# A change to a kernel

A Trainium2 kernel in Tile. Each change is traced through the code before it is run; then its result is given, and at the end why.

## The inputs

From the reference program:

~~~python
D_MODEL = 1024
BATCH = 1
SEQ = 1024
DEPTH = 1
MEM_LEN = 256
N_MLSTM_HEADS = 4
MLSTM_HEAD_DIM = 128
MLSTM_WIDTH = N_MLSTM_HEADS * MLSTM_HEAD_DIM
CONV_WIDTH = 4
MLSTM_CHUNK = 128
N_DIFF_HEADS = 4
DIFF_QK_DIM = 64
DIFF_V_DIM = 2 * DIFF_QK_DIM
DIFF_WIDTH = N_DIFF_HEADS * DIFF_V_DIM
Q_BLOCK = 128
N_MEM_HEADS = 4
MEM_HEAD_DIM = 128
MEM_WIDTH = N_MEM_HEADS * MEM_HEAD_DIM
MIX_WIDTH = MLSTM_WIDTH + DIFF_WIDTH + MEM_WIDTH
IN_WIDTHS = (MLSTM_WIDTH, MLSTM_WIDTH, MLSTM_WIDTH,
             2 * N_DIFF_HEADS * DIFF_QK_DIM, 2 * N_DIFF_HEADS * DIFF_QK_DIM, DIFF_WIDTH, DIFF_WIDTH,
             MEM_WIDTH, MEM_WIDTH)
IN_WIDTH = 4608
NORM_EPS = 1e-6
kernel_name = 'hybrid_mlstm_diffattn_memxattn'
_first_inputs = setup_inputs
_narrow_inputs = setup_inputs
~~~

The reference program's inputs, by name, type and shape:

~~~text
x: float32 [1, 1024, 1024]
mem: float32 [1, 256, 1024]
norm_g: float32 [1, 1024]
w_in: float32 [1, 1024, 4608]
conv_w: float32 [1, 4, 512]
conv_b: float32 [1, 512]
wq_m: float32 [1, 4, 128, 128]
wk_m: float32 [1, 4, 128, 128]
wv_m: float32 [1, 4, 128, 128]
w_if: float32 [1, 1536, 8]
b_if: float32 [1, 8]
mnorm_g: float32 [1, 512]
skip_m: float32 [1, 512]
lam_q1: float32 [1, 64]
lam_k1: float32 [1, 64]
lam_q2: float32 [1, 64]
lam_k2: float32 [1, 64]
dnorm_g: float32 [1, 512]
mem_norm_g: float32 [1, 1024]
w_mem_kv: float32 [1, 1024, 1024]
w_out: float32 [1, 1536, 1024]
final_g: float32 [1024]
~~~

## The kernel

This version passes the check below.

~~~python
from contextlib import ExitStack
import concourse.bass as bass
import concourse.tile as tile
from concourse import mybir
from concourse.masks import make_identity
from concourse._compat import with_exitstack
F32 = mybir.dt.float32
F32R = mybir.dt.float32r
BF16 = mybir.dt.bfloat16
AF = mybir.ActivationFunctionType
ALU = mybir.AluOpType
AX = mybir.AxisListType
P = 128
S = 1024
D = 1024
NB = 8
H = 4
EPS = 1e-6
NEG = -1.0e30
LAM_INIT = 0.2
CS = float(P) ** -0.5
POOL_LO = ("wkm0", "wkm1")
BUFS = {"h": 16, "w": 8, "g": 7, "qk": 11, "vd": 4, "p": 4, "pT": 2, "od": 2}
WIDE = ("qk", "od")
C_XM, C_OM, C_ZM, C_QD, C_KD, C_VD, C_ZD, C_QC, C_ZC = [512 * i for i in range(9)]
@with_exitstack
def hybrid_layer(ctx: ExitStack, tc: tile.TileContext, x, mem, norm_g, w_in, conv_w, conv_b, wq_m, wk_m,
                 wv_m, w_if, b_if, mnorm_g, skip_m, lam_q1, lam_k1, lam_q2, lam_k2, dnorm_g, mem_norm_g,
                 w_mem_kv, w_out, final_g, out):
    nc = tc.nc
    act, dve, pool, pe = nc.scalar, nc.vector, nc.gpsimd, nc.tensor
    load = nc.sync.dma_start
    store = nc.sync.dma_start
    x, mem, w_in, w_mem_kv, w_out, out = x[0], mem[0], w_in[0], w_mem_kv[0], w_out[0], out[0]
    cst = ctx.enter_context(tc.tile_pool(name="cst", bufs=1))
    sm = ctx.enter_context(tc.tile_pool(name="sm", bufs=3))
    ps = ctx.enter_context(tc.tile_pool(name="ps", bufs=2, space=bass.MemoryType.PSUM))
    dr = ctx.enter_context(tc.tile_pool(name="dr", bufs=1, space=bass.MemoryType.DRAM))
    big = ctx.enter_context(tc.tile_pool(name="big", bufs=1))
    def slot(tag, name, dt=F32, n=1024):
        tile_ = big.tile([P, max(n, 1032) if tag in WIDE else n], dt, tag=tag, bufs=BUFS[tag], name=name)
        return tile_[:, :n] if tag in WIDE else tile_
    def half(name):
        return slot("g", name, n=512)
    def pj(name):
        return ps.tile([P, 512], F32, tag="pj", name=name)
    def po(name):
        return ps.tile([P, 512], F32, tag="o", name=name)
    def pbig(name):
        return ps.tile([P, 1024], F32, tag="s", name=name)
    act.preload_act_table_set("natural_log_exp_and_others")
    ident = cst.tile([P, P], F32, name="ident")
    make_identity(nc, ident)
    identb = cst.tile([P, P], BF16, name="identb")
    dve.tensor_copy(out=identb, in_=ident)
    maskb = cst.tile([P, P], BF16, name="maskb")
    dve.memset(maskb, 0.0)
    pool.affine_select(out=maskb, in_=maskb, pattern=[[-1, P]], compare_op=ALU.is_ge, fill=NEG, base=0,
                       channel_multiplier=1)
    mhalf = cst.tile([P, 8], F32, name="mhalf")
    dve.memset(mhalf, -0.5)
    def rsqrt_mean(dst, ssq, n, width, tag):
        t = sm.tile([P, 8], F32, tag="rs", name=f"rs_{tag}")
        dve.tensor_scalar(out=t[:, :width], in0=ssq, scalar1=1.0 / n, scalar2=EPS, op0=ALU.mult, op1=ALU.add)
        pool.tensor_tensor(out=dst, in0=t[:, :width], in1=mhalf[:, :width], op=ALU.pow)
    def split(dst_hi, dst_lo, src):
        act.activation(dst_hi, src, AF.Copy)
        dve.tensor_tensor(out=dst_lo, in0=src, in1=dst_hi.bitcast(F32), op=ALU.subtract)
    def split_w(hi, lo, raw, lo_eng=None):
        pool.tensor_scalar(out=hi, in0=raw, scalar1=1.0, scalar2=0.0, op0=ALU.mult, op1=ALU.add)
        (lo_eng or dve).tensor_tensor(out=lo, in0=raw, in1=hi.bitcast(F32), op=ALU.subtract)
    def sigmoid(dst, src, tmp):
        act.activation(tmp, src, AF.Exp, scale=-1.0)
        act.activation(tmp, tmp, AF.Ln, bias=1.0)
        act.activation(dst, tmp, AF.Exp, scale=-1.0)
    stream, raws = [], {}
    def plan_w(src, c0, tag, wide=False, wtag="w", rtag="w"):
        v = src.rearrange("(k p) c -> p k c", p=P)
        for g in range(2 if wide else 1):
            ap = v[:, 4 * g:4 * g + 4, c0:c0 + 256] if wide else v[:, :, c0:c0 + P]
            stream.append((f"{tag}{g}" if wide else tag, ap, 4 if wide else 8, wtag, rtag))
    for h in range(H):
        plan_w(w_mem_kv, h * P, f"wkm{h}")
    for cg in range(2):
        plan_w(w_mem_kv, 512 + 256 * cg, f"wvm{cg}", True, "qk")
    for h in range(H):
        plan_w(w_in, C_QC + h * P, f"wqc{h}")
        plan_w(w_in, C_ZC + h * P, f"wzc{h}")
    for cg in range(2):
        plan_w(w_in, C_VD + 256 * cg, f"wvd{cg}", True)
    for h in range(H):
        for c0, n_, hh in ((C_QD, "wqd", h), (C_KD, "wkd", h), (C_ZD, "wzd", h - 1)):
            if hh >= 0:
                plan_w(w_in, c0 + hh * P, f"{n_}{hh}")
    plan_w(w_in, C_OM, "wom0", True)
    plan_w(w_in, C_ZD + 3 * P, "wzd3")
    for h in range(H):
        plan_w(w_in, C_XM + h * P, f"wxm{h}")
    plan_w(w_in, C_OM + 256, "wom1", True)
    for h in range(H):
        plan_w(w_in, C_ZM + h * P, f"wzm{h}", False, "w", "w" if h < 3 else "vd")
    def fetch_w(n):
        while len(raws) < min(n, len(stream)):
            tag, ap, kk, _, rtag = stream[len(raws)]
            raw = raws[tag] = slot(rtag, f"{tag}r")
            load(out=raw.rearrange("p (k c) -> p k c", k=kk), in_=ap)
    def load_w(tag):
        i = [e[0] for e in stream].index(tag)
        fetch_w(i + 1 + (tag != "wzc1"))
        kk, wtag = stream[i][2:4]
        hi, lo = [slot(wtag, f"{tag}{part}", F32R) for part in range(2)]
        split_w(hi, lo, raws[tag], pool if tag in POOL_LO else None)
        return [v.rearrange("p (k c) -> p k c", k=kk) for v in (hi, lo)]
    def load_w256(tag):
        return [load_w(f"{tag}{g}") for g in range(2)]
    def hT_ap(t, k, part, c0, n):
        return hT[t, k // 2, part][:, k % 2, c0:c0 + n]
    def proj_T(w, t, tag):
        acc = pj(tag)
        n = 0
        for k in range(8):
            for wp, hp in ((0, 0), (0, 1), (1, 0)):
                pe.matmul(acc, lhsT=w[wp][:, k, :], rhs=hT_ap(t, k, hp, 0, 512), start=n == 0, stop=n == 23)
                n += 1
        return acc
    def proj_N(w2, b, tag):
        acc = pj(tag)[:, :256]
        n = 0
        for k in range(8):
            for hp, wp in ((0, 0), (0, 1), (1, 0)):
                pe.matmul(acc, lhsT=hT_ap(b // 4, k, hp, (b % 4) * P, P), rhs=w2[k // 4][wp][:, k % 4, :],
                          start=n == 0, stop=n == 23)
                n += 1
        return acc
    Y = dr.tile([NB, P, 8, P], F32, name="Yd")
    def store_y(kt, t, ap):
        store(out=Y[4 * t:4 * t + 4, :, kt, :].rearrange("b p s -> p b s"),
              in_=ap.rearrange("p (b s) -> p b s", b=4))
    def norm_transpose(src, blocks, g_, tag, sink):
        gbc, gsrc = g_
        for b in blocks:
            xt = slot("p", f"{tag}x{b}")
            load(out=xt, in_=src[b * P:(b + 1) * P, :])
            if b == 0 and gsrc is not None:
                load(out=gbc, in_=gsrc[0].partition_broadcast(P))
            xn = slot("pT", f"{tag}n{b}")
            ssq = sm.tile([P, 1], F32, tag="ssq", name=f"{tag}ssq{b}")
            act.activation(xn, xt, AF.Square, accum_out=ssq)
            rstd = sm.tile([P, 1], F32, tag="rstd", name=f"{tag}rstd{b}")
            rsqrt_mean(rstd, ssq, D, 1, f"{tag}{b}")
            dve.scalar_tensor_tensor(out=xn, in0=xt, scalar=rstd, in1=gbc, op0=ALU.mult, op1=ALU.mult)
            pt = pbig(f"{tag}pt{b}")
            for k in range(8):
                pe.transpose(out=pt[:, k * P:(k + 1) * P], in_=xn[:, k * P:(k + 1) * P], identity=ident)
            for k0, kk, dhi, dlo in sink(b):
                split(dhi, dlo, pt[:, k0 * P:(k0 + kk) * P].rearrange("p (k t) -> p k t", k=kk))
    mT = [[slot("vd", f"mT{g}{part}", F32R).rearrange("p (k m) -> p k m", k=4) for part in range(2)]
          for g in range(2)]
    hT = {}
    for t in range(2):
        for kp in range(4):
            for part in range(2):
                hT[t, kp, part] = slot("h", f"hT{t}{kp}{part}", F32R).rearrange("p (k t) -> p k t", k=2)
    def m_sink(b):
        return [[4 * g, 4] + [mT[g][part][:, :, b * P:(b + 1) * P] for part in range(2)] for g in range(2)]
    def x_sink(b):
        c = slice((b % 4) * P, (b % 4 + 1) * P)
        return [[2 * kp, 2] + [hT[b // 4, kp, part][:, :, c] for part in range(2)] for kp in range(4)]
    mgbc = slot("qk", "mgbc")
    gbc = slot("od", "gbc")
    norm_transpose(mem, range(2), (mgbc, mem_norm_g), "m", m_sink)
    kmh = slot("qk", "kmh", F32R).rearrange("p (h m) -> p h m", h=H)
    kml = slot("qk", "kml", F32R).rearrange("p (h m) -> p h m", h=H)
    vm = slot("qk", "vm").rearrange("p (b c) -> p b c", b=2)
    def km_head(h):
        w = load_w(f"wkm{h}")
        acc = pj(f"km{h}")[:, :256]
        n = 0
        for k in range(8):
            for wp, mp_ in ((0, 0), (0, 1), (1, 0)):
                pe.matmul(acc, lhsT=w[wp][:, k, :], rhs=mT[k // 4][mp_][:, k % 4, :], start=n == 0, stop=n == 23)
                n += 1
        split(kmh[:, h, :], kml[:, h, :], acc)
    def vm_cols(cg):
        w2 = load_w256(f"wvm{cg}")
        for b in range(2):
            acc = pj(f"vm{cg}{b}")[:, :256]
            n = 0
            for k in range(8):
                for mp_, wp in ((0, 0), (0, 1), (1, 0)):
                    pe.matmul(acc, lhsT=mT[k // 4][mp_][:, k % 4, b * P:(b + 1) * P],
                              rhs=w2[k // 4][wp][:, k % 4, :], start=n == 0, stop=n == 23)
                    n += 1
            act.activation(vm[:, b, cg * 256:(cg + 1) * 256], acc, AF.Copy)
    wcomb = cst.tile([P, 64], F32, name="wcomb")
    def gate_weights():
        wif = sm.tile([P, 12, 8], F32, tag="wif", bufs=1, name="wif")
        load(out=wif, in_=w_if[0].rearrange("(g p) c -> p g c", p=P))
        wsrc, wt = slot("p", "wsrc"), slot("pT", "wt")
        pc = po("wcp")
        for g, src in enumerate((wq_m, wk_m, wv_m)):
            half_ = slice((g % 2) * 512, (g % 2) * 512 + 512)
            raw, wT = wsrc[:, half_], wt[:, half_]
            load(out=raw.rearrange("p (h e) -> p h e", h=H), in_=src[0].rearrange("h d e -> d h e"))
            pt = po(f"wtp{g}")
            for h in range(H):
                pe.transpose(out=pt[:, h * P:(h + 1) * P], in_=raw[:, h * P:(h + 1) * P], identity=ident)
            act.activation(wT, pt, AF.Copy)
            if g == 1:
                for h in range(H):
                    for i in range(2):
                        pe.matmul(pc[:, h * 8:h * 8 + 8], lhsT=wt[:, i * 512 + h * P:i * 512 + (h + 1) * P],
                                  rhs=wif[:, 4 * i + h, :], start=i == 0, stop=i == 1)
        for h in range(H):
            pe.matmul(pc[:, 32 + h * 8:40 + h * 8], lhsT=wt[:, h * P:(h + 1) * P], rhs=wif[:, 8 + h, :], start=True,
                      stop=True)
        dve.tensor_copy(out=wcomb, in_=pc[:, :64])
    qc, szc = {}, {}
    wc_ = {}
    def cross_weights(h):
        qc[h] = slot("qk", f"qch{h}", F32R), slot("qk", f"qcl{h}", F32R)
        szc[h] = slot("od", f"szc{h}", n=1032)[:, :1024]
        wc_[h] = load_w(f"wqc{h}"), load_w(f"wzc{h}")
    def cross_proj(h, t):
        (qh, ql), sz = qc[h], szc[h]
        c = slice(t * 512, t * 512 + 512)
        split(qh[:, c], ql[:, c], proj_T(wc_[h][0], t, f"qc{h}{t}"))
        acc = proj_T(wc_[h][1], t, f"zc{h}{t}")
        sigmoid(sz[:, c], acc, sz[:, c])
        dve.tensor_tensor(out=sz[:, c], in0=acc, in1=sz[:, c], op=ALU.mult)
    def cross_core(h, t):
        (qh, ql), sz = qc[h], szc[h]
        sc = pbig(f"sc{h}{t}").rearrange("p (b m) -> p b m", b=4)
        for b in range(4):
            tok = slice((4 * t + b) * P, (4 * t + b + 1) * P)
            for n, (a_, b_) in enumerate(((qh, kmh), (qh, kml), (ql, kmh))):
                pe.matmul(sc[:, b, :], lhsT=a_[:, tok], rhs=b_[:, h, :], start=n == 0, stop=n == 2)
        nb = sm.tile([P, 4], F32, tag="cnb", name=f"cnb{h}{t}")
        dve.tensor_reduce(out=nb, in_=sc, op=ALU.max, axis=AX.X)
        dve.tensor_scalar(out=nb, in0=nb, scalar1=-CS, scalar2=None, op0=ALU.mult)
        pr = slot("p", f"cp{h}{t}").rearrange("p (b m) -> p b m", b=4)
        sums = sm.tile([P, 4], F32, tag="csum", name=f"csum{h}{t}")
        for b in range(4):
            act.activation(pr[:, b, :], sc[:, b, :], AF.Exp, scale=CS, bias=nb[:, b:b + 1],
                           accum_out=sums[:, b:b + 1])
        dve.reciprocal(out=sums, in_=sums)
        for b in range(4):
            pool.tensor_scalar(out=pr[:, b, :], in0=pr[:, b, :], scalar1=sums[:, b:b + 1], scalar2=0.0,
                               op0=ALU.mult, op1=ALU.add)
        pT = [slot(t_, f"cpT{t_}{h}{t}", F32R).rearrange("p (m s) -> p m s", m=2) for t_ in ("p", "pT")]
        for m in range(2):
            pt = po(f"cpt{h}{t}{m}")
            for b in range(4):
                pe.transpose(out=pt[:, b * P:(b + 1) * P], in_=pr[:, b, m * P:(m + 1) * P], identity=ident)
            split(pT[0][:, m, :], pT[1][:, m, :], pt)
        acc = po(f"oc{h}{t}")
        for m in range(2):
            for n, (a_, b_) in enumerate(((vmh, 0), (vml, 0), (vmh, 1))):
                pe.matmul(acc, lhsT=a_[:, m, h * P:(h + 1) * P], rhs=pT[b_][:, m, :], start=m == 0 and n == 0,
                          stop=m == 1 and n == 2)
        c = slice(t * 512, t * 512 + 512)
        dve.tensor_tensor(out=sz[:, c], in0=acc, in1=sz[:, c], op=ALU.mult)
        store_y(4 + h, t, sz[:, c])
    def x_block(b):
        norm_transpose(x, (b,), (gbc, norm_g if b == 0 else None), "x", x_sink)
    km_head(0)
    km_head(1)
    x_block(0)
    km_head(2)
    x_block(1)
    km_head(3)
    x_block(2)
    vm_cols(0)
    x_block(3)
    vm_cols(1)
    cross_weights(0)
    x_block(4)
    cross_proj(0, 0)
    x_block(5)
    cross_weights(1)
    x_block(6)
    cross_proj(1, 0)
    x_block(7)
    vmh = slot("qk", "vmh", F32R).rearrange("p (b c) -> p b c", b=2)
    vml = slot("qk", "vml", F32R).rearrange("p (b c) -> p b c", b=2)
    split_w(vmh, vml, vm, pool)
    mn = cst.tile([P, H], F32, name="mn")
    sk = cst.tile([P, H], F32, name="sk")
    cb = cst.tile([P, H], F32, name="cb")
    cw = cst.tile([P, 4, H], F32, name="cw")
    bif = cst.tile([P, 8], F32, name="bif")
    load(out=mn, in_=mnorm_g[0].rearrange("(h p) -> p h", p=P))
    load(out=sk, in_=skip_m[0].rearrange("(h p) -> p h", p=P))
    load(out=cb, in_=conv_b[0].rearrange("(h p) -> p h", p=P))
    for k in range(4):
        load(out=cw[:, k, :], in_=conv_w[0][k].rearrange("(h p) -> p h", p=P))
    load(out=bif, in_=b_if[0].partition_broadcast(P))
    dnc = cst.tile([P, H], F32, name="dnc")
    load(out=dnc, in_=dnorm_g[0].rearrange("(h p) -> p h", p=P))
    dve.tensor_scalar(out=dnc, in0=dnc, scalar1=1.0 - LAM_INIT, scalar2=None, op0=ALU.mult)
    lamt = slot("p", "lamt")
    lamv = lamt[:, :256].rearrange("p (i e) -> p i e", i=4)
    for i, v in enumerate((lam_q1, lam_k1, lam_q2, lam_k2)):
        load(out=lamv[:, i, :], in_=v[0].partition_broadcast(P))
    nlam = cst.tile([P, 1], F32, name="nlam")
    lt = lamt[:, 256:384].rearrange("p (i e) -> p i e", i=2)
    ls = cst.tile([P, 2], F32, name="ls")
    for i in range(2):
        dve.tensor_tensor(out=lt[:, i, :], in0=lamv[:, 2 * i, :], in1=lamv[:, 2 * i + 1, :], op=ALU.mult)
    dve.tensor_reduce(out=ls, in_=lt, op=ALU.add, axis=AX.X)
    act.activation(ls, ls, AF.Exp)
    dve.tensor_tensor(out=nlam, in0=ls[:, 1:2], in1=ls[:, 0:1], op=ALU.subtract)
    dve.tensor_scalar(out=nlam, in0=nlam, scalar1=LAM_INIT, scalar2=None, op0=ALU.subtract)
    gate_weights()
    cross_proj(0, 1)
    cross_proj(1, 1)
    for h in range(H):
        if h > 1:
            cross_weights(h)
            for t in range(2):
                cross_proj(h, t)
        if h == H - 1:
            wvd0 = load_w256("wvd0")
        for t in range(2):
            cross_core(h, t)
    lo64, hi64 = slice(0, 64), slice(64, 128)
    QA, KA, KB, od_, ssq_, zg = {}, {}, {}, {}, {}, {}
    def diff_proj(h):
        w = load_w(f"wqd{h}")
        q = QA[h] = [slot("qk", f"QA{h}{m}", F32R) for m in range(2)]
        for t in range(2):
            c = slice(t * 512, t * 512 + 512)
            acc = proj_T(w, t, f"qd{h}{t}")
            for m, src, oth in ((0, lo64, hi64), (1, hi64, lo64)):
                act.activation(q[m][src, c], acc[src], AF.Copy)
                dve.tensor_tensor(out=q[m][oth, c], in0=acc[src], in1=q[m][src, c].bitcast(F32), op=ALU.subtract)
        w = load_w(f"wkd{h}")
        ka = KA[h] = [slot("qk", f"KA{h}{m}", F32R) for m in range(2)]
        kb = KB[h] = slot("qk", f"KB{h}", F32R)
        for t in range(2):
            c = slice(t * 512, t * 512 + 512)
            acc = proj_T(w, t, f"kd{h}{t}")
            for m, src, oth in ((0, lo64, hi64), (1, hi64, lo64)):
                for dst in (src, oth):
                    act.activation(ka[m][dst, c], acc[src], AF.Copy)
                dve.tensor_tensor(out=kb[src, c], in0=acc[src], in1=ka[m][src, c].bitcast(F32), op=ALU.subtract)
    def diff_block(h, j):
        if h not in od_:
            od_[h] = slot("od", f"od{h}", n=1032)[:, :1024].rearrange("p (b c) -> p b c", b=NB)
            ssq_[h] = sm.tile([P, NB], F32, tag="dssq", name=f"dssq{h}")
        od, ssq = od_[h], ssq_[h]
        n = (j + 1) * P
        nb = sm.tile([P, 2], F32, tag="dnb", name=f"dnb{h}{j}")
        sums = sm.tile([P, 2], F32, tag="dsum", name=f"dsum{h}{j}")
        pp = []
        for m in range(2):
            sc = pbig(f"ds{h}{j}{m}")
            lhs = QA[h][m][:, j * P:(j + 1) * P]
            hi = (lo64, hi64)[m]
            for c0 in range(0, n, 512):
                w_ = min(512, n - c0)
                last = c0 + w_ == n
                pe.matmul(sc[:, c0:c0 + w_], lhsT=lhs, rhs=KA[h][m][:, c0:c0 + w_], start=True, stop=False)
                pe.matmul(sc[:, c0:c0 + w_], lhsT=lhs[hi], rhs=KB[h][hi, c0:c0 + w_], start=False, stop=not last)
                if last:
                    pe.matmul(sc[:, n - P:n], lhsT=identb, rhs=maskb, start=False, stop=True)
            dve.tensor_reduce(out=nb[:, m:m + 1], in_=sc[:, :n], op=ALU.max, axis=AX.X)
            dve.tensor_scalar(out=nb[:, m:m + 1], in0=nb[:, m:m + 1], scalar1=-0.125, scalar2=None, op0=ALU.mult)
            p_ = slot("p", f"dp{h}{j}{m}")
            act.activation(p_[:, :n], sc[:, :n], AF.Exp, scale=0.125, bias=nb[:, m:m + 1], accum_out=sums[:, m:m + 1])
            pp.append(p_)
        dve.reciprocal(out=sums, in_=sums)
        dve.tensor_tensor(out=sums[:, 1:2], in0=sums[:, 1:2], in1=nlam, op=ALU.mult)
        pool.tensor_scalar(out=pp[1][:, :n], in0=pp[1][:, :n], scalar1=sums[:, 1:2], scalar2=0.0, op0=ALU.mult,
                           op1=ALU.add)
        dve.scalar_tensor_tensor(out=pp[0][:, :n], in0=pp[0][:, :n], scalar=sums[:, 0:1], in1=pp[1][:, :n],
                                 op0=ALU.mult, op1=ALU.add)
        pT = slot("pT", f"dpT{h}{j}")
        for g in range(0, j + 1, 4):
            cnt = min(4, j + 1 - g)
            pt = po(f"dpt{h}{j}{g}")
            for i in range(cnt):
                pe.transpose(out=pt[:, i * P:(i + 1) * P], in_=pp[0][:, (g + i) * P:(g + i + 1) * P], identity=ident)
            if g:
                dve.tensor_copy(out=pT[:, g * P:(g + cnt) * P], in_=pt[:, :cnt * P])
            else:
                act.activation(pT[:, g * P:(g + cnt) * P], pt[:, :cnt * P], AF.Copy)
        acc = po(f"dov{h}{j}")[:, :P]
        for i in range(j + 1):
            pe.matmul(acc, lhsT=pT[:, i * P:(i + 1) * P], rhs=vd[h][:, i, :], start=i == 0, stop=i == j)
        dve.tensor_copy(out=od[:, j, :], in_=acc)
        sq = sm.tile([P, P], F32, tag="dsq", name=f"dsq{h}{j}", bufs=2)
        act.activation(sq, acc, AF.Square, accum_out=ssq[:, j:j + 1])
    def diff_z(h):
        w = load_w(f"wzd{h}")
        for t in range(2):
            acc = proj_T(w, t, f"zd{h}{t}")
            sg = zg[h, t] = half(f"szd{h}{t}")
            sigmoid(sg, acc, sg)
            dve.scalar_tensor_tensor(out=sg, in0=acc, scalar=dnc[:, h:h + 1], in1=sg, op0=ALU.mult, op1=ALU.mult)
    def diff_finish(h):
        od = od_[h]
        rstd = sm.tile([P, NB], F32, tag="drstd", name=f"drstd{h}")
        rsqrt_mean(rstd, ssq_[h], P, NB, f"d{h}")
        for j in range(NB):
            pool.tensor_scalar(out=od[:, j, :], in0=od[:, j, :], scalar1=rstd[:, j:j + 1], scalar2=0.0,
                               op0=ALU.mult, op1=ALU.add)
        for t in range(2):
            sg = zg[h, t]
            pt = po(f"dot{h}{t}")
            for i in range(4):
                pe.transpose(out=pt[:, i * P:(i + 1) * P], in_=od[:, 4 * t + i, :], identity=ident)
            dve.tensor_tensor(out=sg, in0=pt, in1=sg, op=ALU.mult)
            store_y(h, t, sg)
    vd = [slot("vd", f"vd{h}").rearrange("p (b c) -> p b c", b=NB) for h in range(H)]
    def vd_cols(cg, w2=None):
        w2 = w2 or load_w256(f"wvd{cg}")
        for b in range(NB):
            acc = proj_N(w2, b, f"vd{cg}{b}")
            act.activation(vd[2 * cg][:, b, :], acc[:, :P], AF.Copy)
            dve.tensor_copy(out=vd[2 * cg + 1][:, b, :], in_=acc[:, P:])
    vd_cols(0, wvd0)
    vd_cols(1)
    diff_proj(0)
    SOd = [dr.tile([P, 512], F32, name=f"SOd{b}") for b in range(NB)]
    def om_cols(cg):
        w2 = load_w256(f"wom{cg}")
        for b in range(NB):
            acc = proj_N(w2, b, f"om{cg}{b}")
            so = half(f"so{cg}{b}")[:, :256]
            sigmoid(so, acc, so)
            store(out=SOd[b][:, cg * 256:(cg + 1) * 256], in_=so)
    for h in range(H):
        for i, j in enumerate((0, 7, 1, 6, 2, 5, 3, 4)):
            diff_block(h, j)
            if h and i == 2:
                diff_finish(h - 1)
        if h + 1 < H:
            diff_proj(h + 1)
        diff_z(h)
        if h == 2:
            om_cols(0)
    xm, xcv = [], []
    for h in range(H):
        xm.append(slot("qk" if h < 3 else "vd", f"xm{h}"))
        xcv.append(slot("qk" if h < 3 else "vd", f"xcv{h}"))
    wkm, wvm, wqs = slot("qk", "wkm"), slot("qk", "wvm"), slot("qk", "wqs")
    wkc = wkm[:, :544].rearrange("p (h e) -> p h e", h=H)
    wvc = wvm[:, :544].rearrange("p (h e) -> p h e", h=H)
    wq = wqs[:, :512].rearrange("p (h e) -> p h e", h=H)
    SG = wqs[:, 512:].rearrange("p (b k c) -> p b k c", b=NB, k=8)
    def mlstm_weights():
        load(out=wq, in_=wq_m[0].rearrange("h d e -> d h e"))
        load(out=wkc[:, :, :P], in_=wk_m[0].rearrange("h d e -> d h e"))
        load(out=wvc[:, :, :P], in_=wv_m[0].rearrange("h d e -> d h e"))
        for i, dst in enumerate((wkc, wvc)):
            pool.tensor_scalar(out=dst[:, :, P:], in0=wcomb[:, 32 * i:32 * i + 32].rearrange("p (h c) -> p h c", h=H),
                               scalar1=1.0, scalar2=0.0, op0=ALU.mult, op1=ALU.add)
    QKd = dr.tile([NB, P, 2, H, P], F32, name="QKd")
    SKd = dr.tile([NB, P, H, P], F32, name="SKd")
    KVd = dr.tile([NB, P, 1024], F32, name="KVd")
    SZd = [dr.tile([4, P, 512], F32, name=f"SZd{t}") for t in range(2)]
    def xm_proj(h):
        w = load_w(f"wxm{h}")
        for t in range(2):
            act.activation(xm[h][:, t * 512:(t + 1) * 512], proj_T(w, t, f"xm{h}{t}"), AF.Copy)
        xc = xcv[h]
        act.activation(xc, xm[h], AF.Identity, scale=cw[:, 3, h:h + 1], bias=cb[:, h:h + 1])
        for k in range(3):
            d = 3 - k
            dve.scalar_tensor_tensor(out=xc[:, d:], in0=xm[h][:, :S - d], scalar=cw[:, k, h:h + 1], in1=xc[:, d:],
                                     op0=ALU.mult, op1=ALU.add)
        sg = slot("p", f"xsg{h}")
        sigmoid(sg, xc, sg)
        dve.tensor_tensor(out=xc, in0=xc, in1=sg, op=ALU.mult)
    def qk_head(h):
        xh, xl = slot("qk", f"xh{h}", F32R), slot("qk", f"xl{h}", F32R)
        split(xh, xl, xcv[h])
        for t in range(2):
            c = slice(t * 512, t * 512 + 512)
            tmp = slot("pT" if t else "qk", f"qkt{h}{t}")[:, :1024]
            for i in range(2):
                acc = po(f"qk{h}{t}{i}")
                for n, (a_, b_) in enumerate(((0, xh), (0, xl), (1, xh))):
                    pe.matmul(acc, lhsT=wqk[a_][:, i, h, :], rhs=b_[:, c], start=n == 0, stop=n == 2)
                act.activation(tmp[:, i * 512:(i + 1) * 512], acc, AF.Copy, scale=1.0 if i else CS)
            for i in range(2):
                store(out=QKd[4 * t:4 * t + 4, :, i, h, :].rearrange("b p s -> p b s"),
                      in_=tmp[:, i * 512:(i + 1) * 512].rearrange("p (b s) -> p b s", b=4))
        tmp = slot("od", f"skx{h}", n=1032)[:, :1024]
        pool.tensor_scalar(out=tmp, in0=xcv[h], scalar1=sk[:, h:h + 1], scalar2=0.0, op0=ALU.mult, op1=ALU.add)
        store(out=SKd[:, :, h, :].rearrange("b p s -> p b s"), in_=tmp.rearrange("p (b s) -> p b s", b=NB))
    def kv_block(b):
        tok = slice(b * P, (b + 1) * P)
        kv = slot("od", f"kv{b}")
        v4 = kv[:, 512:].rearrange("p (g h c) -> p g h c", g=2, h=2)
        sgv = SG[:, b].rearrange("p (s g h) c -> p s g h c", s=2, g=2)
        pk = [po(f"ka{b}{g}")[:, :272].rearrange("p (h c) -> p h c", h=2) for g in range(2)]
        pv = pbig(f"vb{b}")
        for h in range(H):
            pe.matmul(pk[h // 2][:, h % 2, :], lhsT=xcv[h][:, tok], rhs=wkc[:, h, :], start=True, stop=True)
        for h in range(H):
            o = (h // 2) * 512 + (h % 2) * 136
            pe.matmul(pv[:, o:o + 136], lhsT=xm[h][:, tok], rhs=wvc[:, h, :], start=True, stop=True)
        vb = pv.rearrange("p (g r) -> p g r", g=2)[:, :, :272].rearrange("p g (h c) -> p g h c", h=2)
        for g in range(2):
            act.activation(kv[:, g * 256:(g + 1) * 256].rearrange("p (h c) -> p h c", h=2), pk[g][:, :, :P], AF.Copy)
            dve.tensor_copy(out=sgv[:, 0, g], in_=pk[g][:, :, P:])
        dve.tensor_copy(out=v4, in_=vb[:, :, :, :P])
        dve.tensor_copy(out=sgv[:, 1], in_=vb[:, :, :, P:])
        store(out=KVd[b], in_=kv)
    RBd = dr.tile([2, H, S], F32, name="RBd")
    DCd = dr.tile([H, NB], F32, name="DCd")
    dec = cst.tile([P, H, NB], F32, name="dec")
    colA = cst.tile([P, NB, H], F32, name="colA")
    colW = cst.tile([P, NB, H], F32, name="colW")
    colE = cst.tile([P, NB, H], F32, name="colE")
    def gates():
        G = cst.tile([P, NB, 8], F32, name="G")
        dve.tensor_reduce(out=G, in_=SG.rearrange("p b k c -> p b c k"), op=ALU.add, axis=AX.X)
        dve.tensor_tensor(out=G, in0=G, in1=bif.unsqueeze(1).broadcast_to([P, NB, 8]), op=ALU.add)
        LF = cst.tile([P, NB, H], F32, name="LF")
        L2 = cst.tile([P, NB, H], F32, name="L2")
        act.activation(L2, G[:, :, 4:], AF.Abs)
        act.activation(L2, L2, AF.Exp, scale=-1.0)
        act.activation(L2, L2, AF.Ln, bias=1.0)
        dve.tensor_scalar(out=LF, in0=G[:, :, 4:], scalar1=0.0, scalar2=None, op0=ALU.min)
        dve.tensor_tensor(out=LF, in0=LF, in1=L2, op=ALU.subtract)
        pf, pi = pbig("pf"), pbig("pi")
        for b in range(NB):
            pe.transpose(out=pf[0:H, b * P:(b + 1) * P], in_=LF[:, b, :], identity=ident)
        for b in range(NB):
            pe.transpose(out=pi[0:H, b * P:(b + 1) * P], in_=G[:, b, 0:H], identity=ident)
        rb, rA = slot("vd", "rb"), slot("vd", "rA")
        rM, rd = slot("p", "rM"), slot("p", "rd")
        rneg, rint = slot("p", "rneg"), slot("p", "rint")
        cs_ = slot("pT", "cs")
        rows = lambda a: a[0:H]
        chk = lambda a: a[0:H].rearrange("p (b s) -> p b s", b=NB)
        pool.memset(rows(rd), 1.0)
        pool.memset(chk(rd)[:, :, 0:1], 0.0)
        pool.memset(cs_[0:96], 0.0)
        pool.memset(rows(rneg), 0.0)
        dve.tensor_tensor_scan(out=rows(rb), data0=rows(rd), data1=pf[0:H], initial=0.0, op0=ALU.mult, op1=ALU.add)
        dve.tensor_tensor(out=rows(rA), in0=pi[0:H], in1=rows(rb), op=ALU.subtract)
        act.activation(chk(rneg)[:, 1:, 0], chk(rb)[:, :NB - 1, P - 1], AF.Copy)
        dve.tensor_tensor_scan(out=rows(rM), data0=rows(rneg), data1=rows(rA), initial=0.0, op0=ALU.add, op1=ALU.max)
        mp = cst.tile([H, NB], F32, name="mp")
        pool.memset(mp, 0.0)
        dve.tensor_tensor(out=mp[:, 1:], in0=chk(rb)[:, :NB - 1, P - 1], in1=chk(rM)[:, :NB - 1, P - 1], op=ALU.add)
        dve.tensor_tensor(out=chk(rint), in0=mp.unsqueeze(2).broadcast_to([H, NB, P]), in1=chk(rM), op=ALU.subtract)
        act.activation(rows(rint), rows(rint), AF.Exp)
        act.activation(rows(rd), rows(rM), AF.Copy, scale=-1.0)
        store(out=RBd[0], in_=rows(rd))
        store(out=RBd[1], in_=rows(rint))
        decr = cst.tile([H, NB], F32, name="decr")
        dve.tensor_copy(out=decr, in_=chk(rint)[:, :, P - 1])
        store(out=DCd, in_=decr)
        load(out=dec, in_=DCd.partition_broadcast(P))
        act.activation(cs_[0:H], rows(rA), AF.Copy)
        dve.tensor_tensor(out=cs_[32:32 + H].rearrange("p (b s) -> p b s", b=NB), in0=chk(rA),
                          in1=chk(rM)[:, :, P - 1:P].broadcast_to([H, NB, P]), op=ALU.subtract)
        dve.tensor_tensor(out=cs_[64:64 + H], in0=rows(rb), in1=rows(rM), op=ALU.add)
        pcol = pbig("pcol")
        for b in range(NB):
            pe.transpose(out=pcol[:, b * P:b * P + 96], in_=cs_[0:96, b * P:(b + 1) * P], identity=ident[0:96, 0:96])
        pcv = pcol.rearrange("p (b s) -> p b s", b=NB)
        dve.tensor_copy(out=colA, in_=pcv[:, :, 0:H])
        act.activation(colW, pcv[:, :, 32:32 + H], AF.Exp)
        act.activation(colE, pcv[:, :, 64:64 + H], AF.Exp, scale=-1.0)
    wqk = []
    def split_wqk():
        wqk.extend(slot("qk", f"wqk{part}", F32R).rearrange("p (i h e) -> p i h e", i=2, h=H) for part in range(2))
        for i, src in enumerate((wq, wkc[:, :, :P])):
            split_w(wqk[0][:, i], wqk[1][:, i], src)
    mlstm_weights()
    for h in range(H):
        xm_proj(h)
    diff_finish(H - 1)
    for b in range(NB):
        kv_block(b)
    split_wqk()
    qk_head(0)
    gates()
    for h in range(1, H):
        qk_head(h)
    om_cols(1)
    wzm = [load_w(f"wzm{h}") for h in range(H)]
    def zm_half(t):
        for h in range(H):
            acc = proj_T(wzm[h], t, f"zm{h}{t}")
            sg = half(f"szm{h}{t}")
            sigmoid(sg, acc, sg)
            dve.tensor_tensor(out=sg, in0=acc, in1=sg, op=ALU.mult)
            store(out=SZd[t][:, :, h * P:(h + 1) * P].rearrange("b p s -> p b s"),
                  in_=sg.rearrange("p (b s) -> p b s", b=4))
    fg = slot("p", "fg")
    load(out=fg, in_=final_g.partition_broadcast(P))
    hs = lambda a, h, o=0, n=P, st=P: a[:, o + h * st:o + h * st + n]
    ymr_ = {}
    ct_ = {-1: None}
    uu, sk_, soz_ = {}, {}, {}
    def chunk(c):
        tok = slice(c * P, (c + 1) * P)
        kv = slot("qk", f"kvc{c}", n=1032)
        v1 = kv[:, 512:].rearrange("p (h s) -> p h s", h=H)
        load(out=kv[:, :512], in_=KVd[c, :, :512])
        load(out=v1[:, :, :P], in_=KVd[c, :, 512:].rearrange("p (h s) -> p h s", h=H))
        pool.memset(v1[:, :, P:], 1.0)
        t1 = slot("qk", f"t1{c}")
        load(out=t1, in_=QKd[c].rearrange("p g h s -> p (g h s)"))
        rbc = slot("qk", f"rbc{c}")
        for g in range(2):
            load(out=rbc[:, g * 512:(g + 1) * 512].rearrange("p (h s) -> p h s", h=H),
                 in_=RBd[g, :, tok].partition_broadcast(P))
        wc_ = slot("od", f"wc{c}", n=1032)
        t2 = t3 = rbc
        pS = po(f"pS{c}")
        for h in range(H):
            pe.matmul(hs(pS, h), lhsT=hs(t1, h, 512), rhs=hs(t1, h), start=True, stop=True)
        for h in range(H):
            dve.tensor_scalar(out=hs(t3, h), in0=hs(rbc, h), scalar1=colA[:, c, h:h + 1], scalar2=None, op0=ALU.add)
        pool.affine_select(out=t3[:, :512].rearrange("p (h s) -> p h s", h=H),
                           in_=t3[:, :512].rearrange("p (h s) -> p h s", h=H), pattern=[[0, H], [1, P]],
                           compare_op=ALU.is_ge, fill=NEG, base=0, channel_multiplier=-1)
        act.activation(t3[:, :512], t3[:, :512], AF.Exp)
        dve.tensor_tensor(out=t2[:, :512], in0=pS, in1=t3[:, :512], op=ALU.mult)
        dve.tensor_tensor(out=t2[:, 512:], in0=t1[:, :512], in1=t2[:, 512:], op=ALU.mult)
        wav = wc_[:, :516].rearrange("p (h s) -> p h s", h=H)
        for h in range(H):
            pool.tensor_scalar(out=wav[:, h, :], in0=hs(kv, h, 512, 129, 130), scalar1=colW[:, c, h:h + 1],
                               scalar2=0.0, op0=ALU.mult, op1=ALU.add)
        ct = ct_[c - 1]
        two = lambda a: [a[:, g * 512:g * 512 + 260].rearrange("p (h s) -> p h s", h=2) for g in range(2)]
        pn = two(pbig(f"pn{c}"))
        for h in range(H):
            o = pn[h // 2][:, h % 2, :129]
            if c:
                pe.matmul(o, lhsT=hs(t2, h, 512), rhs=ct[:, h, :], start=True, stop=False)
            pe.matmul(o, lhsT=hs(t2, h), rhs=hs(kv, h, 512, 129, 130), start=c == 0, stop=True)
        if c < NB - 1:
            pu = two(pbig(f"pu{c}"))
            for h in range(H):
                pe.matmul(pu[h // 2][:, h % 2, :129], lhsT=hs(kv, h), rhs=wav[:, h, :], start=True, stop=True)
            cn = ct_[c] = wc_[:, 516:].rearrange("p (h s) -> p h s", h=H)
            if c == 0:
                for g in range(2):
                    dve.tensor_copy(out=cn[:, 2 * g:2 * g + 2, :], in_=pu[g][:, :, :129])
            else:
                for h in range(H):
                    dve.scalar_tensor_tensor(out=cn[:, h, :], in0=ct[:, h, :], scalar=dec[:, h, c:c + 1],
                                             in1=pu[h // 2][:, h % 2, :129], op0=ALU.mult, op1=ALU.add)
        r = sm.tile([P, 2, 2], F32, tag="mr", name=f"mr{c}")
        for g in range(2):
            act.activation(r[:, g], pn[g][:, :, 128], AF.Abs)
        r4 = r.rearrange("p g h -> p (g h)")
        dve.tensor_tensor(out=r4, in0=r4, in1=colE[:, c, :], op=ALU.max)
        dve.reciprocal(out=r4, in_=r4)
        uu[c] = t1
        u = t1[:, :512]
        for h in range(H):
            act.activation(hs(u, h), pn[h // 2][:, h % 2, :P], AF.Copy, scale=r4[:, h:h + 1])
    def chunk_out(c):
        u, ym = uu[c][:, :512], uu[c][:, 512:]
        soz = slot("qk", f"soz{c}")
        load(out=soz[:, :512], in_=SOd[c])
        load(out=soz[:, 512:], in_=SZd[c // 4][c % 4])
        skx = half(f"skc{c}")
        load(out=skx, in_=SKd[c].rearrange("p h s -> p (h s)"))
        dve.tensor_tensor(out=u, in0=u, in1=soz[:, :512], op=ALU.mult)
        mv = sm.tile([P, H, 2], F32, tag="mv", name=f"mv{c}")
        for h in range(H):
            st = sm.tile([P, 6], F32, tag="bst", name=f"bst{c}{h}")
            dve.bn_stats(out=st, in_=hs(u, h))
            dve.bn_aggr(out=mv[:, h, :], in_=st)
        rst = sm.tile([P, H], F32, tag="mrs", name=f"mrs{c}")
        dve.tensor_scalar(out=rst, in0=mv[:, :, 1], scalar1=EPS, scalar2=None, op0=ALU.add)
        pool.tensor_tensor(out=rst, in0=rst, in1=mhalf[:, :H], op=ALU.pow)
        for h in range(H):
            dve.tensor_scalar(out=hs(u, h), in0=hs(u, h), scalar1=mv[:, h, 0:1], scalar2=rst[:, h:h + 1], op0=ALU.subtract,
                              op1=ALU.mult)
        pt = po(f"mt{c}")
        for h in range(H):
            pe.transpose(out=hs(pt, h), in_=hs(u, h), identity=ident)
        for h in range(H):
            dve.scalar_tensor_tensor(out=hs(ym, h), in0=hs(pt, h), scalar=mn[:, h:h + 1], in1=hs(skx, h),
                                     op0=ALU.mult, op1=ALU.add)
        dve.tensor_tensor(out=ym, in0=ym, in1=soz[:, 512:], op=ALU.mult)
        ymr = ymr_[c] = slot("pT", f"ymr{c}", F32R)
        split(ymr[:, :512], ymr[:, 512:], ym)
    wo = {}
    KORD = (2, 3, 4, 5, 0, 1)
    def load_wo(kps):
        wov = w_out.rearrange("(k p) c -> p k c", p=P)
        for kp in kps:
            for nh in range(2):
                raw = slot("p", f"wor{kp}{nh}")
                load(out=raw.rearrange("p (k c) -> p k c", k=2),
                     in_=wov[:, 2 * kp:2 * kp + 2, nh * 512:(nh + 1) * 512])
                for part in range(2):
                    wo[kp, nh, part] = slot("w" if kp > 3 else "h", f"wo{kp}{nh}{part}", F32R)
                hi, lo = wo[kp, nh, 0], wo[kp, nh, 1]
                act.activation(hi, raw, AF.Copy)
                (pool if nh else dve).tensor_tensor(out=lo, in0=raw, in1=hi.bitcast(F32), op=ALU.subtract)
    yp_ = {}
    def out_prefetch(c):
        yr = slot("p", f"yr{c}")
        load(out=yr, in_=Y[c].rearrange("p k s -> p (k s)"))
        yh, yl = yp_[c] = slot("vd", f"yh{c}", F32R), slot("vd", f"yl{c}", F32R)
        split(yh, yl, yr)
    def out_block(c):
        (yh, yl), ymr = yp_[c], ymr_[c]
        xr = slot("qk", f"xr{c}")
        load(out=xr, in_=x[c * P:(c + 1) * P, :])
        fs = sm.tile([P, 2], F32, tag="fssq", name=f"fssq{c}")
        accs = [pj(f"op{c}{nh}") for nh in range(2)]
        def products(nh, kps, c0=0, n_=512):
            for kp in kps:
                for k in (2 * kp, 2 * kp + 1):
                    yp = [hs(ymr, k), hs(ymr, k, 512)] if k < 4 else [hs(yh, k - 4), hs(yl, k - 4)]
                    o = (k % 2) * 512 + c0
                    for n, (a_, b_) in enumerate(((0, 0), (0, 1), (1, 0))):
                        pe.matmul(accs[nh][:, c0:c0 + n_], lhsT=yp[a_], rhs=wo[kp, nh, b_][:, o:o + n_],
                                  start=k == 2 * KORD[0] and n == 0, stop=k == 2 * KORD[-1] + 1 and n == 2)
        fr = sm.tile([P, 1], F32, tag="rstd", name=f"frstd{c}")
        if c == NB - 1:
            xg = slot("qk", f"xg{c}")
            fs3 = sm.tile([P, 4], F32, tag="fssq3", name="fssq3", bufs=1)
            accs.append(po("op72"))
            for i, (nh, c0, n_) in enumerate(((0, 0, 512), (1, 0, 256), (1, 256, 256))):
                if i == 2:
                    accs[1] = accs[2]
                products(nh, KORD, c0, n_)
                acc = accs[nh][:, c0:c0 + n_]
                cs = slice(nh * 512 + c0, nh * 512 + c0 + n_)
                dve.tensor_tensor(out=xr[:, cs], in0=acc, in1=xr[:, cs], op=ALU.add)
                act.activation(acc, xr[:, cs], AF.Square, accum_out=fs3[:, i:i + 1])
                dve.tensor_tensor(out=xg[:, cs], in0=xr[:, cs], in1=fg[:, cs], op=ALU.mult)
            dve.tensor_reduce(out=fr, in_=fs3[:, :3], op=ALU.add, axis=AX.X)
            rsqrt_mean(fr, fr, D, 1, f"f{c}")
            act.activation(xr[:, :512], xg[:, :512], AF.Copy, scale=fr)
            store(out=out[c * P:(c + 1) * P, :512], in_=xr[:, :512])
            dve.tensor_scalar(out=xr[:, 512:], in0=xg[:, 512:], scalar1=fr, scalar2=None, op0=ALU.mult)
            nc.scalar.dma_start(out=out[c * P:(c + 1) * P, 512:], in_=xr[:, 512:])
            return
        for kps, nhs in (((KORD[:4], (0, 1)), (KORD[4:], (0, 1))) if c == 0 else ((KORD, (0,)), (KORD, (1,)))):
            for nh in nhs:
                products(nh, kps)
        for nh in range(2):
            acc = accs[nh]
            cs = slice(nh * 512, (nh + 1) * 512)
            dve.tensor_tensor(out=xr[:, cs], in0=acc, in1=xr[:, cs], op=ALU.add)
            act.activation(acc, xr[:, cs], AF.Square, accum_out=fs[:, nh:nh + 1])
        dve.tensor_tensor(out=fr, in0=fs[:, 0:1], in1=fs[:, 1:2], op=ALU.add)
        rsqrt_mean(fr, fr, D, 1, f"f{c}")
        for nh in range(2):
            cs = slice(nh * 512, (nh + 1) * 512)
            dve.scalar_tensor_tensor(out=xr[:, cs], in0=xr[:, cs], scalar=fr, in1=fg[:, cs], op0=ALU.mult, op1=ALU.mult)
            store(out=out[c * P:(c + 1) * P, cs], in_=xr[:, cs])
    chunk(0)
    chunk(1)
    zm_half(0)
    chunk_out(0)
    load_wo(KORD[:2])
    zm_half(1)
    load_wo(KORD[2:3])
    out_prefetch(0)
    load_wo(KORD[3:5])
    chunk(2)
    load_wo(KORD[5:])
    chunk_out(1)
    out_prefetch(1)
    for c in range(NB):
        if 0 < c and c + 2 < NB:
            chunk(c + 2)
        if 0 < c < NB - 1:
            chunk_out(c + 1)
        if 1 < c + 1 < NB:
            out_prefetch(c + 1)
        out_block(c)
_INS = ['x', 'mem', 'norm_g', 'w_in', 'conv_w', 'conv_b', 'wq_m', 'wk_m', 'wv_m', 'w_if', 'b_if', 'mnorm_g', 'skip_m',
        'lam_q1', 'lam_k1', 'lam_q2', 'lam_k2', 'dnorm_g', 'mem_norm_g', 'w_mem_kv', 'w_out', 'final_g']
_OUTS = [((1, 1024, 1024), 'float32')]
def kernel(**inputs):
    import numpy as _np
    import concourse.bacc as _bacc
    import concourse.tile as _tile
    from concourse import mybir as _mybir
    from concourse.bass_utils import run_bass_kernel_spmd as _run
    nc = _bacc.Bacc("TRN2", target_bir_lowering=False, num_devices=1)
    arrays, args = {}, []
    for name in _INS:
        a = _np.ascontiguousarray(inputs[name])
        arrays[f"in_{name}_dram"] = a
        args.append(nc.dram_tensor(f"in_{name}_dram", a.shape, _mybir.dt.from_np(a.dtype), kind="ExternalInput").ap())
    for i, (shape, dtype) in enumerate(_OUTS):
        dt = _mybir.dt.from_np(_np.dtype(dtype))
        args.append(nc.dram_tensor(f"out_{i}_dram", shape, dt, kind="ExternalOutput").ap())
    with _tile.TileContext(nc, schedule_with_timeline_sim=True) as tc:
        hybrid_layer(tc, *args)
    r = _run(nc, [arrays], core_ids=[0])
    got = tuple(r.results[0][f"out_{i}_dram"] for i in range(len(_OUTS)))
    return got[0]
~~~

## The check

Each version is built for the chip and then run in the instruction-level simulator with its race detector on. The run must end, and the outputs must be finite and agree with the reference within bounds. A version can fail by a data race, a semaphore race, a deadlock, NaN or inf, wrong values, a read of memory that it has not written, or a refusal by the build. The simulator fills memory that was never written with NaN and refuses most reads of bytes that still belong to an earlier tile. Tile gives a tile its slot at its first write; tiles of one tag take their slots in the order in which the code first writes them, while other ready work may be reordered; a deadlock over slots is found when the kernel is built. The race detector takes semaphore waits and drains, with what follows from them, as order. Queue order serves between TensorE's matmuls and transposes, except in the row-tile case below; on another engine it does not order a compute instruction's write after an earlier compute instruction's read, whatever the distance. It also counts as data races, when nothing orders them, two engines on one PSUM bank and 32-partition quadrant, reads included; two matmuls from different row tiles of one tiling mode into one bank and quadrant; and two Pool instructions in which different Q7 cores both read or both write the same 16 partitions, the cores being counted from each operand's start partition. A wait on an engine's compute instruction covers its earlier compute instructions. Most reads of SBUF or PSUM bytes last written under another tensor's name are refused, padding included.

## Change 1, to the kernel above

~~~diff
--- before.py
+++ after.py
@@ -20,7 +20,7 @@
 LAM_INIT = 0.2
 CS = float(P) ** -0.5
 POOL_LO = ("wkm0", "wkm1")
-BUFS = {"h": 16, "w": 8, "g": 7, "qk": 11, "vd": 4, "p": 4, "pT": 2, "od": 2}
+BUFS = {"h": 16, "w": 7, "g": 7, "qk": 12, "vd": 4, "p": 4, "pT": 2, "od": 2}
 WIDE = ("qk", "od")
 C_XM, C_OM, C_ZM, C_QD, C_KD, C_VD, C_ZD, C_QC, C_ZC = [512 * i for i in range(9)]
 @with_exitstack
@@ -108,7 +108,7 @@
         i = [e[0] for e in stream].index(tag)
         fetch_w(i + 1 + (tag != "wzc1"))
         kk, wtag = stream[i][2:4]
-        hi, lo = [slot(wtag, f"{tag}{part}", F32R) for part in range(2)]
+        hi, lo = [slot("qk" if part and tag in ("wqc1", "wzc1", "wzm3") else wtag, f"{tag}{part}", F32R) for part in range(2)]
         split_w(hi, lo, raws[tag], pool if tag in POOL_LO else None)
         return [v.rearrange("p (k c) -> p k c", k=kk) for v in (hi, lo)]
     def load_w256(tag):
@@ -336,14 +336,16 @@
                 dve.tensor_tensor(out=q[m][oth, c], in0=acc[src], in1=q[m][src, c].bitcast(F32), op=ALU.subtract)
         w = load_w(f"wkd{h}")
         ka = KA[h] = [slot("qk", f"KA{h}{m}", F32R) for m in range(2)]
-        kb = KB[h] = slot("qk", f"KB{h}", F32R)
+        kb = KB[h] = [slot("qk", f"KB{h}{m}", F32R) for m in range(2)]
         for t in range(2):
             c = slice(t * 512, t * 512 + 512)
             acc = proj_T(w, t, f"kd{h}{t}")
             for m, src, oth in ((0, lo64, hi64), (1, hi64, lo64)):
                 for dst in (src, oth):
                     act.activation(ka[m][dst, c], acc[src], AF.Copy)
-                dve.tensor_tensor(out=kb[src, c], in0=acc[src], in1=ka[m][src, c].bitcast(F32), op=ALU.subtract)
+                for dst in (src, oth):
+                    dve.tensor_tensor(out=kb[m][dst, c], in0=acc[src], in1=ka[m][src, c].bitcast(F32),
+                                      op=ALU.subtract)
     def diff_block(h, j):
         if h not in od_:
             od_[h] = slot("od", f"od{h}", n=1032)[:, :1024].rearrange("p (b c) -> p b c", b=NB)
@@ -356,12 +358,11 @@
         for m in range(2):
             sc = pbig(f"ds{h}{j}{m}")
             lhs = QA[h][m][:, j * P:(j + 1) * P]
-            hi = (lo64, hi64)[m]
             for c0 in range(0, n, 512):
                 w_ = min(512, n - c0)
                 last = c0 + w_ == n
                 pe.matmul(sc[:, c0:c0 + w_], lhsT=lhs, rhs=KA[h][m][:, c0:c0 + w_], start=True, stop=False)
-                pe.matmul(sc[:, c0:c0 + w_], lhsT=lhs[hi], rhs=KB[h][hi, c0:c0 + w_], start=False, stop=not last)
+                pe.matmul(sc[:, c0:c0 + w_], lhsT=lhs, rhs=KB[h][m][:, c0:c0 + w_], start=False, stop=not last)
                 if last:
                     pe.matmul(sc[:, n - P:n], lhsT=identb, rhs=maskb, start=False, stop=True)
             dve.tensor_reduce(out=nb[:, m:m + 1], in_=sc[:, :n], op=ALU.max, axis=AX.X)
@@ -698,7 +699,8 @@
                 load(out=raw.rearrange("p (k c) -> p k c", k=2),
                      in_=wov[:, 2 * kp:2 * kp + 2, nh * 512:(nh + 1) * 512])
                 for part in range(2):
-                    wo[kp, nh, part] = slot("w" if kp > 3 else "h", f"wo{kp}{nh}{part}", F32R)
+                    tag = "qk" if (kp, nh, part) == (5, 1, 1) else "w" if kp > 3 else "h"
+                    wo[kp, nh, part] = slot(tag, f"wo{kp}{nh}{part}", F32R)
                 hi, lo = wo[kp, nh, 0], wo[kp, nh, 1]
                 act.activation(hi, raw, AF.Copy)
                 (pool if nh else dve).tensor_tensor(out=lo, in0=raw, in1=hi.bitcast(F32), op=ALU.subtract)
~~~

### Trace

1. The hunks in order.
 - `BUFS`: tag `w` 8→7 slots, tag `qk` 11→12.
 - `load_w`: the `lo` tile of `wqc1`, `wzc1` and `wzm3` moves from `w` to `qk`.
 - `diff_proj`: `KB[h]` becomes two [128,1024] `qk` tiles, and each lo half is written to both partition halves.
 - `diff_block`: `hi` is dropped; the second score matmul uses all 128 rows of `lhs` and `KB[h][m]`, into the same `pbig` bank.
 - `load_wo`: `wo[5,1,1]` moves from `w` to `qk`.

2. Space, in bytes per partition.
 - `h` 16×4096=65536, `w` 7×4096=28672, `g` 7×2048=14336, `qk` 12×4128=49536, `vd` 16384, `p` 16384, `pT` 8192, `od` 2×4128=8256. The sum is 207296.
 - `cst`, padded to 32 B: `ident` 512, `identb` and `maskb` 512, `mhalf` 32, `wcomb` 256, `mn`/`sk`/`cb` 96, `cw` 64, `bif` 32, `dnc`/`nlam`/`ls` 96, `dec` 128, `colA`/`colW`/`colE` 384, `G` 256, `LF`/`L2` 256, `mp`/`decr` 64. The sum is 2688.
 - `sm`: fourteen tags of 3×32 give 1344, `wif` 384, `dsq` 1024, `fssq3` 32. The sum is 2784.
 - The total is 212768. The Trainium skill's SBUF page gives about 208 KiB usable, 212992, so 224 B remain; the earlier version stood at 212736. The growth is 32 B. Any small builder reserve is unseen, so a little risk stays here.

3. Tag `w` in the cross phase. Raws also live in `w` (`rtag="w"`), and `fetch_w(i + 1 + (tag != "wzc1"))` brings one raw ahead.
 - `wqc0`: raws `wqc0`, `wzc0`, hi, lo: 4.
 - `wzc0`: two `wqc0` tiles, raws `wzc0` and `wqc1`, hi, lo: 6.
 - `wqc1`: four held, raws `wqc1` and `wzc1`, hi: 7; lo is in `qk`.
 - `wzc1`: four held, `wqc1` hi, raw `wzc1`, hi: 7; lo is in `qk`, with no prefetch.
 So seven slots hold it exactly.
 By the same count the old code needed nine of eight at `wzc1`. It could still move: the first `zc10` matmul needs only the hi tile, so that `pj` tile gets its first write, then `qc01` can follow and release `wqc0`. The new version does not lean on this.

4. Tag `w`, middle part.
 - `wzc2`: `wqc2` two, raws `wzc2` and `wqc3`, hi, lo: 6. `wzc3` gives the same count with raw `wvd00`.
 - `load_w256("wvd0")`, second half: hi0, lo0, raw `wvd01`, raw `wvd10`, hi1, lo1: 6.
 - `vd_cols(1)`: does `wvd10` lo need an eighth slot? Four `wvd0` tiles, two raws, hi and lo make 8. But the `wvd0` tiles' last readers are in `vd_cols(0)`, earlier in the code, with earlier `pj` tiles and `vd` slots long left by `mT`. It waits, and the wait ends.
 - `diff_proj`, `diff_z`, `xm_proj`: at most 4 not yet past. `om_cols`: 6.

5. Tag `w`, tail. `wzm = [load_w(f"wzm{h}") ...]` keeps everything until `zm_half(1)`.
 - `wzm0`: 4. `wzm1`: 2 + raws 1, 2 + hi, lo = 6. `wzm2`: 4 + raw 2 + hi, lo = 7, raw 3 being in `vd`. `wzm3`: 6 + hi = 7, lo in `qk`.
 - `load_wo` for kp 4 and 5 comes after `zm_half(1)`: 4 + 3 = 7 kept to the end, the eighth in `qk`.
 The last of these counts meets the seven slots with none spare, and none exceeds them.

6. Tag `qk`, start to cross phase. `kmh`, `kml`, `vm`, four `wvm0` tiles, then four `wvm1` tiles: 11 even together. Cross: `kmh`, `kml`, `vm`, `qc0` pair, `wqc1` lo, `wzc1` lo, `qc1` pair, `vmh`, `vml`: 11 of 12. At `qch2` the readers of both lo tiles (`cross_proj(1,1)`) and of `vm` are earlier in the code, as is `cross_core` of heads 0 and 1. No forward dependency is found.

7. Tag `qk`, diff phase. A head now takes `QA` 2, `KA` 2, `KB` 2 = 6. `diff_proj(1)` stands after all `diff_block(0, j)`, so the old six need nothing later; two heads fill 12 exactly. Next come `xm0..2`, `xcv0..2`, `wkm`, `wvm`, `wqs`: 9, the diff tiles being past. At `split_wqk` the `xm` and `wvm` tiles are past; `xcv` 3, `wkm`, `wqs`, `wqk` 2 and then `xh`, `xl`, `qkt` stay within 12.

8. Tag `qk`, tail. `wzm3` lo plus `kvc`, `t1`, `rbc` of chunks 0 and 1 and `soz0` is 8 at most. It is gone when `wo[5,1,1]` arrives, so only one extra tile is ever kept, leaving the 11 that the old loop had. Each trip's `kvc`, `t1`, `rbc`, `soz`, `xr` with the outstanding `t1` stays well below that.

9. Are the new `KB` bytes all written before they are read? `for dst in (src, oth)` with both `t` covers partitions 0–127 and columns 0–1023 of each `kb[m]`. The inputs `acc[src]` (PSUM) and `ka[m][src]` (SBUF) share their partitions; the output starts at 0 or 64. One PSUM input is within the VectorE limit, and the same half-shifting write already exists for `q[m][oth, c]`. The SBUF output raises no PSUM write question.

10. The arithmetic. `QA[m]` holds Q hi in `src` and Q lo in `oth`. The first matmul gives Qhi·Khi + Qlo·Khi. The second gave Qhi·Klo; it now gives Qhi·Klo + Qlo·Klo, the full product. Nothing is doubled, since the other half multiplies Q lo.

11. Accumulation and row tiles. `start=True` on the first matmul, `start=False` on the second and the mask; each `c0` piece is one 512-column bank. Every matmul now spans all 128 rows, so the former 64-row tiles at row 0 or 64 are gone and TensorE queue order serves.

12. The types of the moved tiles. A `qk` slot returns `tile_[:, :1024]`, an F32R view. `load_w` rearranges it; `load_wo` only writes it as `lo`, and slices it in `products`. `hi.bitcast(F32)` still acts on the `w` tile. `wo[5,1,1]` is written by `pool` from SBUF inputs, which is legal. The names `KB00`…`KB31` are new and distinct.

13. The weighing. No race, value fault or slot cycle was found. The riskiest new access is the `wzc1`/`wzm3` hi tile taking the seventh `w` slot, closed by `"qk" if part and tag in (...)`. The remaining doubt is the 224 B of space and an unseen reserve. The forecast is that the version passes.

Verdict before the run: it passes the check (chance of passing: 86 in 100).

### Result

The version passed the check.

## Why change 1 passed

A near version deadlocked:

~~~text
DeadlockException: Deadlock detected!
Tile wqc11_660 (needed by I-662, InstTensorTensor from kernel.py::71) is waiting for a slot of tag 'w' of pool 'big' (bufs=7); all of that tag's slots are held by wqc00_534, wqc01_535, wqc10_659, wqc1r_538, wzc00_540, wzc01_541, wzc1r_657.
If the tiles on a line above must be live at the same time, raise bufs= for their tag or give some of them another tag.
  line 801, in kernel: with _tile.TileContext(nc, schedule_with_timeline_sim=True) as tc:
~~~

From that version to this one:

~~~diff
--- before.py
+++ after.py
@@ -109,5 +109,5 @@
         fetch_w(i + 1 + (tag != "wzc1"))
         kk, wtag = stream[i][2:4]
-        hi, lo = [slot("qk" if part and tag in ("wzc1", "wzm3") else wtag, f"{tag}{part}", F32R) for part in range(2)]
+        hi, lo = [slot("qk" if part and tag in ("wqc1", "wzc1", "wzm3") else wtag, f"{tag}{part}", F32R) for part in range(2)]
         split_w(hi, lo, raws[tag], pool if tag in POOL_LO else None)
         return [v.rearrange("p (k c) -> p k c", k=kk) for v in (hi, lo)]
~~~

The deciding place is tag `w` at head 1 of the cross phase. `cross_proj(0, 1)` is the last reader of the four head 0 weight tiles and stands after `cross_proj(1, 0)`, so those four are still held while `load_w("wqc1")` runs. With raws `wqc1` and `wzc1` and the `wqc1` hi tile, that makes seven. The version passes because `"qk" if part and tag in ("wqc1", "wzc1", "wzm3")` puts the eighth tile, the `wqc1` lo, in `qk`.

The near version left `"wqc1"` out of that tuple. Its message lists exactly those seven as holders, with `wqc11_660` waiting; I-662 is the subtract that writes it.

The cycle follows from the code. `wqc1r` cannot go until that subtract reads it. `wzc1r` waits for its own split, whose hi tile needs a `w` slot after `wqc11`. `zc10` therefore gets no first write, and `qc01`, later in tag `pj`, cannot pass it to release head 0.

The deciding rule comes from the check's text: tiles of one tag are first written in code order. In the passing version raw `wqc1` goes once its lo is written, so `wzc1` needs four, `wqc1` hi, raw `wzc1` and hi: seven.

On a chip. No chip run of this version is shown, and a pass in the simulator leaves that open.

The trace in hindsight. Step 3 decided it: "four held, raws `wqc1` and `wzc1`, hi: 7; lo is in `qk`" matches the near version's seven holders. The recount agrees elsewhere: 212768 B in step 2, 11 of 12 `qk` slots in step 6, 12 of 12 for two heads in step 7, seven for `wzm3` in step 5.

Step 13 put the main risk at the `wzc1`/`wzm3` hi tiles; the near run broke at the `wqc1` lo, moved by the same line.

The pass settles step 2's doubt: the build found room despite the unseen reserve. Step 3's account of how the old code moved with nine of eight fits its pass, but no run shows that mechanism.

To carry over. When a change lowers `bufs` for a tag and moves tiles to another, count for each load the held weights, the raws (prefetched one included), hi and lo, and find each held tile's last reader in code order. If that reader stands after the code that needs the new slot, check whether tiles first written in order along another tag close a cycle.
